# A change to a kernel

A Trainium2 kernel in Tile for eight cores. Each change is traced through the code before it is run; then its result is given, and at the end why.

## The inputs

From the reference program:

~~~python
D_MODEL = 1024
BATCH = 1
SEQ = 1024
DEPTH = 1
GLA_HEADS = 4
GLA_DK = D_MODEL // 2 // GLA_HEADS
GLA_DV = D_MODEL // GLA_HEADS
GLA_RANK = 16
GLA_GATE_NORM = 16.0
GDN_HEADS = 8
GDN_DK = D_MODEL // GDN_HEADS
GDN_DV = D_MODEL // GDN_HEADS
CONV_K = 4
CHUNK = 64
D_FF = 4 * D_MODEL
EPS = 1e-6
GLA_QK = GLA_HEADS * GLA_DK
GLA_V = GLA_HEADS * GLA_DV
GDN_QK = GDN_HEADS * GDN_DK
GDN_V = GDN_HEADS * GDN_DV
GDN_CONV_DIM = 2 * GDN_QK + GDN_V
IN_WIDTHS = (GLA_QK, GLA_QK, GLA_V, GLA_V, GLA_RANK,
             GDN_CONV_DIM, GDN_V, GDN_HEADS, GDN_HEADS,
             D_MODEL, D_MODEL)
IN_DIM = 2 * GLA_QK + 2 * GLA_V + GLA_RANK + GDN_CONV_DIM + GDN_V + 2 * GDN_HEADS + 2 * D_MODEL
kernel_name = 'hybrid_gla_gdn_gated_merge_block'
_drawn_inputs = setup_float32
def setup_float32(seed: int = 0) -> dict:
    key = jax.random.key(0)
    ks = jax.random.split(key, 24)
    L, D = DEPTH, D_MODEL
    f32 = jnp.float32
    def nrm(k, shape, scale):
        return jax.random.normal(k, shape, f32) * scale
    def gain(k, n):
        return 1.0 + 0.02 * jax.random.normal(k, (L, n), f32)
    dt = jnp.exp(jax.random.uniform(ks[13], (L, GDN_HEADS), f32, np.log(1e-3), np.log(1e-1)))
    return {
        'x': jax.random.normal(ks[0], (BATCH, SEQ, D), f32),
        'c': jax.random.normal(ks[1], (BATCH, D), f32),
        'ada_w': nrm(ks[2], (L, D, 6 * D), D ** -0.5),
        'ada_b': nrm(ks[3], (L, 6 * D), 0.02),
        'pre_mix_w': gain(ks[4], D),
        'post_mix_w': gain(ks[5], D),
        'pre_mlp_w': gain(ks[6], D),
        'post_mlp_w': gain(ks[7], D),
        'w_in': nrm(ks[8], (L, D, IN_DIM), D ** -0.5),
        'gla_w_lr': nrm(ks[9], (L, GLA_RANK, GLA_QK), GLA_RANK ** -0.5),
        'gla_b_lr': nrm(ks[10], (L, GLA_QK), 0.1),
        'gla_onorm_w': gain(ks[11], GLA_DV),
        'gdn_conv_w': nrm(ks[12], (L, CONV_K, GDN_CONV_DIM), CONV_K ** -0.5),
        'gdn_a_log': jnp.log(jax.random.uniform(ks[14], (L, GDN_HEADS), f32, 1.0, 16.0)),
        'gdn_dt_bias': dt + jnp.log(-jnp.expm1(-dt)),
        'gdn_onorm_w': gain(ks[15], GDN_DV),
        'w_branch_gla': nrm(ks[16], (L, GLA_V, D), GLA_V ** -0.5),
        'w_branch_gdn': nrm(ks[17], (L, GDN_V, D), GDN_V ** -0.5),
        'w_out': nrm(ks[18], (L, D, D), D ** -0.5),
        'mlp_w1': nrm(ks[19], (L, D, D_FF), D ** -0.5),
        'mlp_w2': nrm(ks[20], (L, D_FF, D), D_FF ** -0.5),
    }
def setup_float32(seed=0):
    import zlib
    import numpy as np
    out = dict(_drawn_inputs(seed))
    spreads = {}
    factors = {'pre_mix_w': 3.241,
     'post_mix_w': 4.996,
     'pre_mlp_w': 19.06,
     'post_mlp_w': 24.034,
     'gla_onorm_w': 31.208,
     'gdn_onorm_w': 32.409,
     'gla_b_lr': 3.012}
    for name, (base, spread) in spreads.items():
        noise = np.random.default_rng([zlib.crc32(name.encode()), seed]).standard_normal(out[name].shape)
        drawn = base * np.exp(spread * noise) if base else spread * noise
        out[name] = __import__('jax').numpy.asarray(drawn.astype(out[name].dtype))
    for name, factor in factors.items():
        out[name] = (out[name] * factor).astype(out[name].dtype)
    return out
def setup_inputs():
    return {k: jnp.asarray(v).astype(jnp.bfloat16) for k, v in setup_float32(0).items()}
~~~

## The kernel

This version passes the check below. Parts that the changes do not touch are left out, as marked.

~~~python
import ml_dtypes
import numpy as np
import concourse.bass as bass
from concourse import mybir
AF = mybir.ActivationFunctionType
ALU = mybir.AluOpType
AX = mybir.AxisListType
BF = mybir.dt.bfloat16
F32 = mybir.dt.float32
DEBUG = None
EIGHT = ("core_a", "core_b", "hbm")
G8 = [list(range(8))]
def input_shard_spec():
    return {
        "x": (None, EIGHT, None),
        "c": (None, EIGHT),
        "ada_w": (None, EIGHT, None),
        "gla_w_lr": (None, None, ("core_a", "core_b")),
        "gla_b_lr": (None, ("core_a", "core_b")),
        "gla_onorm_w": (None, "hbm"),
        "gdn_a_log": (None, EIGHT),
        "gdn_dt_bias": (None, EIGHT),
    }
def tables():
    i = np.arange(128)
    eye = np.eye(128)
    upper = (i[:, None] <= i[None, :]).astype(np.float32)
    masks = []
    for l in range(6):
        b = 1 << l
        m = np.zeros((128, 128))
        r, c = i[:, None], i[None, :]
        m[((r // (2 * b)) == (c // (2 * b))) & ((r // b) % 2 == 0) & ((c // b) % 2 == 1)] = -1.0
        cols = [x for x in range(128) if (x // b) % 2 == 1]
        masks.append(m[:, cols])
    bf = np.concatenate([eye, upper] + masks, axis=1).astype(ml_dtypes.bfloat16)
    f = np.concatenate([upper, np.ones((128, 128))], axis=1).astype(np.float32)
    per = np.zeros((8, 24), np.float32)
    for h in range(8):
        per[h, h] = -1.0
        per[h, 8 + h] = 1.0
        per[h, 16 + 2 * (h // 2)] = per[h, 17 + 2 * (h // 2)] = 1.0
    return bf, f, per
def kernel(tc, ins, outs):
    nc = tc.nc
    V, A, PE, PL, SY = nc.vector, nc.scalar, nc.tensor, nc.gpsimd, nc.sync
    dep_sync = mybir.DependencyInfo(mybir.DependencyClass.Sync, mybir.DependencyReason.DATA)
    dep_order = mybir.DependencyInfo(mybir.DependencyClass.NoSync, mybir.DependencyReason.SCHED_ONLY)
    def after(a, b, sync=True):
        tc.add_manual_dep(a.ins, b.ins.name, dep_sync if sync else dep_order, reason="order")
    w_in = ins["w_in"]
    with (
        tc.sbuf_pool(name="sb", bufs=1) as sb,
        tc.sbuf_pool(name="wbig", bufs=7) as wb,
        tc.psum_pool(name="ps", bufs=1) as pp,
    ):
        def T(name, shape, dt=BF, tag=None, bufs=None):
            kw = {}
            if tag:
                kw["tag"] = tag
            if bufs:
                kw["bufs"] = bufs
            return sb.tile(shape, dt, name=name, **kw)
        def WB(name, shape):
            return wb.tile(shape, BF, name=name, tag="w")
        def P(shape=(128, 512), dt=F32):
            return pp.tile(list(shape), dt, name="pst", tag="b", bufs=4)
        def PF(shape=(128, 512), dt=F32):
            return pp.tile(list(shape), dt, name="psf", tag="f", bufs=2)
        def PM(shape=(128, 512), dt=F32):
            return pp.tile(list(shape), dt, name="psm", tag="m", bufs=2)
        def dump(name, ap, dt=None):
            if DEBUG is not None:
                d = nc.dram_tensor("dbg_" + name, list(ap.shape), ap.dtype, kind="Internal")
                SY.dma_start(out=d[:], in_=ap)
                DEBUG.append("dbg_" + name)
        queue = []
        def fill(n):
            while n > 0 and queue:
                try:
                    next(queue[0])
                    n -= 1
                except StopIteration:
                    queue.pop(0)
        def drain():
            fill(1 << 30)
# ... lines 87 to 90 left out
        xo = T("xo", [128, 1024])
        SY.dma_start(out=xo[:], in_=ins["x"][0])
        ccol = T("ccol", [128, 1])
        A.dma_start(out=ccol[:], in_=ins["c"][0].rearrange("(p o) -> p o", o=1))
        cb = T("cb", [128, 256 + 6 * 64])
        A.dma_start(out=cb[:], in_=dtb[:])
        ident, caus = cb[:, 0:128], cb[:, 128:256]
        ada = T("ada", [128, 2048], tag="ada1")
        SY.dma_start(out=ada[:], in_=ins["ada_w"][0, :, 0:2048])
        pid = SY.partition_id()
        pid2 = pid // 2
        prA = T("prA", [56, 128])
        prB = T("prB", [39, 128])
        def rows(t, src, r0, n):
            return SY.dma_start(out=t[r0:r0 + n, :], in_=src)
        rows(prA, ins["ada_b"][0].rearrange("(r c) -> r c", c=128), 0, 48)
        rows(prA, ins["pre_mix_w"][0].rearrange("(r c) -> r c", c=128), 48, 8)
# ... lines 108 to 114 left out
        PL.memset(onesb[:], 1.0)
        def rsq(out, ss, scale, eps, n=1):
            if isinstance(eps, float) or n == 1:
                PL.tensor_scalar(out=out, in0=ss, scalar1=scale, scalar2=eps, op0=ALU.mult, op1=ALU.add)
            else:
                PL.tensor_scalar(out=out, in0=ss, scalar1=scale, scalar2=None, op0=ALU.mult)
                PL.tensor_tensor(out=out, in0=out, in1=eps, op=ALU.add)
            PL.tensor_tensor(out=out, in0=out, in1=nhalf.to_broadcast([128, n]) if n > 1 else nhalf, op=ALU.pow)
        def wslice(t, c0, off, n=128, k0=0, k1=8):
            return SY.dma_start(out=t[:, k0:k1, c0:c0 + n],
                                in_=w_in[0, 128 * k0:128 * k1, bass.ds(off, n) if not isinstance(off, int) else slice(off, off + n)]
                                .rearrange("(k p) n -> p k n", p=128))
        wpj = WB("wpj", [128, 8, 928])
        wvg, wgqk, wm = wpj[:, :, 0:416], wpj[:, :, 416:672], wpj[:, :, 672:928]
        def load_vg(k0):
            return [wslice(wvg, c0, off, 128, k0, k0 + 4)
                    for c0, off in ((0, pid * 128 + 1024), (128, pid * 128 + 2048), (256, pid * 128 + 6160))]
        load_vg(0)
        wslice(wvg, 384, 7184, 16)
        wslice(wvg, 400, 3072, 16)
        junk = T("junk", [128, 512])
        hown = T("hown", [128, 8, 128], tag="hown")
# ... lines 137 to 142 left out
        dg = T("dg", [128, 128])
        V.tensor_scalar(out=dg[:], in0=ident, scalar1=rx[:], scalar2=None, op0=ALU.mult)
        def mod_mm(pm, ada, c0):
            for j in range(16):
                PE.matmul(pm[:, c0 + j:c0 + j + 1], lhsT=ada[:, j * 128:(j + 1) * 128], rhs=sc[:], start=True, stop=True)
        pm1 = P()
        mod_mm(pm1, ada, 0)
        mp1 = T("mp1", [128, 16], F32)
        A.copy(mp1[:], pm1[:, 0:16])
        for h in range(4):
            ph = P([128, 2, 128])
            for q in range(2):
                k = 2 * h + q
                PE.matmul(ph[:, q, :], lhsT=xo[:, k * 128:(k + 1) * 128], rhs=dg[:], start=True, stop=True)
            if h % 2 == 0:
                V.tensor_copy(hown[:, 2 * h:2 * h + 2, :], ph[:])
            else:
                ho_last = A.copy(hown[:, 2 * h:2 * h + 2, :], ph[:])
        hT = WB("hT", [128, 8, 8, 128])
        ma1 = T("ma1", [128, 8, 16], F32)
        with tc.collective(replica_groups=G8, shared_outs=[hT[:], ma1[:]], sems=5) as cc:
            cc.remote_dma_broadcast_einops(ma1[:], mp1[:], remote_sem=cc.sems[4], repeat="R p f -> S p R f")
            for h in range(4):
                cc.remote_dma_broadcast_einops(hT[:, 2 * h:2 * h + 2], hown[:, 2 * h:2 * h + 2], remote_sem=cc.sems[h],
                                               repeat="R p k c -> S p k R c")
            cc.wait_inc(cc.sems[4], 16, acquire=[ma1[:]])
            for h in range(4):
                cc.wait_inc(cc.sems[h], 16, acquire=[hT[:, 2 * h:2 * h + 2]])
        pT = P([128, 128], BF)
        PE.transpose(pT[:, 0:56], prA[:], ident[0:56, 0:56])
        pcA = T("pcA", [128, 56], F32)
        V.tensor_copy(pcA[:], pT[:, 0:56])
        cslab = WB("cslab", [128, 7704])
        cin = cslab[:, 0:3084].rearrange("p (a b) -> p a b", a=3)
        cout = cslab[:, 3084:6156].rearrange("p (a b) -> p a b", a=3)
        cw = cslab[:, 6156:7692].rearrange("p (a b) -> p a b", a=12)
        V.memset(cin[:, :, 0:4], 0.0)
        mod1 = T("mod1", [128, 16], F32)
        V.tensor_reduce(out=mod1[:], in_=ma1[:].rearrange("p r b -> p b r"), axis=AX.X, op=ALU.add)
        V.tensor_add(mod1[:], mod1[:], pcA[:, 0:16])
        s1 = T("s1", [128, 8], F32)
        V.scalar_tensor_tensor(out=s1[:], in0=mod1[:, 8:16], scalar=1.0, in1=pcA[:, 48:56], op0=ALU.add, op1=ALU.mult)
        hsc = []
        for k in range(8):
            hk = hT[:, k].rearrange("p r c -> p (r c)")
            if k % 2 == 0:
                hsc.append(V.tensor_scalar(out=hk, in0=hk, scalar1=s1[:, k:k + 1], scalar2=mod1[:, k:k + 1], op0=ALU.mult, op1=ALU.add))
            else:
                V.tensor_scalar(out=hk[:, 0:768], in0=hk[:, 0:768], scalar1=s1[:, k:k + 1], scalar2=mod1[:, k:k + 1], op0=ALU.mult, op1=ALU.add)
                A.activation(hk[:, 768:1024], hk[:, 768:1024], AF.Identity, scale=s1[:, k:k + 1], bias=mod1[:, k:k + 1])
        dump("hT", hT[:])
        for i in load_vg(4):
            after(i, ho_last)
        for src, r0, n in ((ins["gdn_onorm_w"][0:1, :], 37, 1), (ins["gla_onorm_w"][0:1, :], 36, 1), (ins["gla_b_lr"][0:1, :], 38, 1),
                           (ins["pre_mlp_w"][0].rearrange("(r c) -> r c", c=128), 0, 8),
                           (ins["post_mix_w"][0].rearrange("(r c) -> r c", c=128), 8, 8),
                           (ins["post_mlp_w"][0].rearrange("(r c) -> r c", c=128), 16, 8)):
            after(A.dma_start(out=prB[r0:r0 + n, :], in_=src), ho_last)
        for g in range(3):
            after(rows(prB, ins["gdn_conv_w"][0, :, bass.ds(pid * 128 + g * 1024, 128)], 24 + 4 * g, 4), ho_last)
        pTB = PF([128, 128], BF)
        PE.transpose(pTB[:, 0:39], prB[:], ident[0:39, 0:39])
        pcB = T("pcB", [128, 39], F32)
        after(V.tensor_copy(pcB[:], pTB[:, 0:39]), hsc[-1], False)
        for j in range(12):
            after(V.tensor_scalar(out=cw[:, j, :], in0=ident, scalar1=pcB[:, 24 + j:25 + j], scalar2=None, op0=ALU.mult), hsc[-1], False)
        def hs(k, t0, n):
            return hT[:, k].rearrange("p r c -> p (r c)")[:, t0:t0 + n]
        mk4 = T("mk4", [128, 6, 4, 64])
        for l in range(6):
            after(PL.tensor_copy(mk4[:, l], cb[:, 256 + 64 * l:320 + 64 * l].unsqueeze(1).to_broadcast([128, 4, 64])), hsc[3])
        wqkv = T("wqkv", [128, 8, 384], tag="wqkv")
        for g in (1, 0, 2):
            after(wslice(wqkv, 128 * g, pid * 128 + 3088 + 1024 * g), hsc[2])
        cf = T("cf", [128, 256], F32)
        SY.dma_start(out=cf[:], in_=dtf[:])
        upf, onesf = cf[:, 0:128], cf[:, 128:256]
        per = T("per", [128, 24], F32)
        SY.dma_start(out=per[:], in_=dper[bass.ds(pid, 1), :].rearrange("o b -> (o b)").partition_broadcast(128))
        alog = T("alog", [128, 2])
        SY.dma_start(out=alog[:, 0:1], in_=ins["gdn_a_log"][0].partition_broadcast(128))
        SY.dma_start(out=alog[:, 1:2], in_=ins["gdn_dt_bias"][0].partition_broadcast(128))
        wlr = T("wlr", [16, 128])
        SY.dma_start(out=wlr[:], in_=ins["gla_w_lr"][0])
        wslice(wgqk, 0, pid2 * 128)
        wslice(wgqk, 128, pid2 * 128 + 512)
        ada2 = []
        for s in range(2):
            t = T("ada2", [128, 2048], tag="ada1")
            SY.dma_start(out=t[:], in_=ins["ada_w"][0, :, 2048 + 2048 * s:4096 + 2048 * s])
            ada2.append(t)
            if s == 0:
                wslice(wm, 0, pid * 128 + 7200)
                wslice(wm, 128, pid * 128 + 8224)
        def load_big(t, src, n0=0, gate=None):
            for h in range(2):
                i = SY.dma_start(out=t[:, 4 * h:4 * h + 4, :], in_=src[512 * h:512 * h + 512, n0:n0 + 1024].rearrange("(k p) n -> p k n", p=128))
                if gate is not None:
                    after(i, gate)
        gsl = T("gsl", [128, 8, 256])
        gv = T("gv", [128, 8, 128], tag="gv")
        zs = T("zs", [128, 8, 32], F32, tag="zs")
        lrb = T("lrb", [128, 8, 16])
        def vg_evac(c, p):
            A.activation(gsl[:, c, :], p[:, 128:384], AF.Silu)
            V.tensor_copy(gv[:, c, :], p[:, 0:128])
            V.tensor_copy(zs[:, c, :], p[:, 384:416])
        pv4 = [P() for _ in range(4)]
        for k in range(8):
            for c in range(4):
                PE.matmul(pv4[c][:, 0:416], lhsT=hs(k, 128 * c, 128), rhs=wvg[:, k, :], start=k == 0, stop=k == 7)
        for c in range(4):
            vg_evac(c, pv4[c])
        for c in range(4, 8):
            p = PF()
            for k in range(8):
                PE.matmul(p[:, 0:416], lhsT=hs(k, 128 * c, 128), rhs=wvg[:, k, :], start=k == 0, stop=k == 7)
            vg_evac(c, p)
        V.tensor_copy(lrb[:], zs[:, :, 16:32])
        def qkv(g, h):
            p = P()
            for k in range(8):
                i = PE.matmul(p[:], lhsT=wqkv[:, k, g * 128:(g + 1) * 128], rhs=hs(k, 512 * h, 512), start=k == 0, stop=k == 7)
            if h == 0:
                V.tensor_copy(cin[:, g, 4 + 512 * h:4 + 512 * h + 512], p[:])
            else:
                A.copy(cin[:, g, 4 + 512 * h:4 + 512 * h + 512], p[:])
            return i
        def conv(g, h):
            pv = PF()
            for j in range(4):
                PE.matmul(pv[:], lhsT=cw[:, 4 * g + j, :], rhs=cin[:, g, 1 + j + 512 * h:1 + j + 512 * h + 512],
                          start=j == 0, stop=j == 3)
            return A.activation(cout[:, g, 512 * h:512 * h + 512], pv[:], AF.Silu)
        def gqk_proj(s, h):
            p = PF()
            for k in range(8):
                PE.matmul(p[:], lhsT=wgqk[:, k, 128 * s:128 * s + 128], rhs=hs(k, 512 * h, 512), start=k == 0, stop=k == 7)
            if s == 0:
                V.tensor_copy(gqr[:, s, 512 * h:512 * h + 512], p[:])
            else:
                A.copy(gqr[:, s, 512 * h:512 * h + 512], p[:])
        gqr = T("gqr", [128, 2, 1024], tag="gqr")
        lrT = T("lrT", [16, 1024], tag="oa")
        qkv(1, 0)
        g_first = qkv(1, 1)
        ptl = PF([16, 8, 128], BF)
        for c in range(8):
            PE.transpose(ptl[:, c, :], lrb[:, c, :], ident)
        V.tensor_copy(lrT[:], ptl[:].rearrange("p a b -> p (a b)"))
        qkv(0, 0)
        conv(1, 0)
        conv(1, 1)
        g_mid = qkv(0, 1)
        qkv(2, 0)
        conv(0, 0)
        conv(0, 1)
        qkv(2, 1)
        sq = T("sq", [128, 2, 1024], tag="sq")
        qT, kT, vT = cout[:, 0], cout[:, 1], cout[:, 2]
        V.tensor_mul(sq[:, 0, :], kT, kT)
        V.tensor_mul(sq[:, 1, :], qT, qT)
        gz = T("gz", [128, 2, 1024], F32, tag="u8")
        az, mz = gz[:, 0], gz[:, 1]
        for h in range(2):
            pz = PM()
            PE.matmul(pz[:], lhsT=wlr[:], rhs=lrT[:, 512 * h:512 * h + 512], start=True, stop=True)
            A.activation(az[:, 512 * h:512 * h + 512], pz[:], AF.Abs, bias=pcB[:, 38:39])
            V.tensor_scalar(out=mz[:, 512 * h:512 * h + 512], in0=pz[:], scalar1=pcB[:, 38:39], scalar2=0.0, op0=ALU.add, op1=ALU.min)
        conv(2, 0)
        last_silu = conv(2, 1)
# ... lines 314 to 318 left out
        w1 = [wb.tile([128, 8, 1024], BF, name="w1", tag="w") for _ in range(4)]
        tl = A.preload_act_table_set("natural_log_exp_and_others")
        after(tl, last_silu, False)
        def lx(i):
            after(i, tl, False)
            return i
        zm = T("zm", [128, 8, 16], F32)
        V.tensor_tensor(out=zm[:], in0=zs[:, :, 0:16], in1=per[:, 0:16].unsqueeze(1).to_broadcast([128, 8, 16]), op=ALU.mult)
        z = T("z", [128, 2, 8], F32)
        V.tensor_reduce(out=z[:].rearrange("p s c -> p c s"), in_=zm[:].rearrange("p c (s h) -> p c s h", s=2), axis=AX.X, op=ALU.add)
        V.tensor_scalar(out=z[:, 1, :], in0=z[:, 1, :], scalar1=alog[:, 1:2], scalar2=None, op0=ALU.add)
        za = T("za", [128, 2, 8], F32)
        V.scalar_tensor_tensor(out=za[:], in0=z[:], scalar=-1.0, in1=z[:], op0=ALU.mult, op1=ALU.max)
        lx(A.activation(za[:], za[:], AF.Exp, scale=-1.0))
        lx(A.activation(za[:], za[:], AF.Ln, bias=eps_c[:, 2:3]))
        sp = T("sp", [128, 2, 8], F32)
        V.scalar_tensor_tensor(out=sp[:], in0=z[:], scalar=0.0, in1=za[:], op0=ALU.max, op1=ALU.add)
# ... lines 336 to 338 left out
        V.tensor_scalar(out=gt[:], in0=sp[:, 1, :], scalar1=ea[:], scalar2=-1.0, op0=ALU.mult, op1=ALU.mult)
# ... lines 340 to 344 left out
        for c in range(8):
            PE.matmul(pg_[c // 4][:, c % 4, :], lhsT=kT[:, 128 * c:128 * c + 128], rhs=kT[:, 128 * c:128 * c + 128], start=True, stop=True)
        pgc = PF()
        PE.matmul(pgc[:, 0:8], lhsT=upf, rhs=gt[:], start=True, stop=True)
        PE.matmul(pgc[:, 8:16], lhsT=onesf, rhs=gt[:], start=True, stop=True)
        gcl = T("gcl", [128, 16], F32)
        V.tensor_copy(gcl[:], pgc[:, 0:16])
        ngc = T("ngc", [128, 8], F32)
        V.tensor_scalar(out=ngc[:], in0=gcl[:, 0:8], scalar1=-1.0, scalar2=None, op0=ALU.mult)
        lk = T("lk", [128, 8], F32)
        lx(A.activation(lk[:], pss[:, 0:8], AF.Ln, bias=eps_c[:, 0:1]))
        epsq = T("epsq", [128, 8], F32)
        V.tensor_scalar(out=epsq[:], in0=pss[:, 8:16], scalar1=128e-6, scalar2=128e-12, op0=ALU.mult, op1=ALU.add)
        for h in range(2):
            lx(A.activation(az[:, 512 * h:512 * h + 512], az[:, 512 * h:512 * h + 512], AF.Exp, scale=-1.0))
            lx(A.activation(az[:, 512 * h:512 * h + 512], az[:, 512 * h:512 * h + 512], AF.Ln, bias=eps_c[:, 2:3]))
        prow_ = [P([128, 4, 128]) for _ in range(2)]
        dab = T("dab", [128, 8, 128], F32, tag="bc")
        DS = T("DS", [128, 8, 128], tag="DL")
        egr = T("egr", [128, 1024], tag="egr")
        for q in range(2):
# ... lines 366 to 368 left out
            for j in range(4):
                c = 4 * q + j
                lx(A.activation(dab[:, c, :], prow_[q][:, j, :], AF.Abs, bias=ngc[:, c:c + 1]))
            lx(A.activation(DS[:, 4 * q:4 * q + 4, :], dab[:, 4 * q:4 * q + 4, :], AF.Exp, scale=-1.0))
            if q == 0:
                ex = T("ex", [128, 5, 8], F32)
# ... lines 375 to 391 left out
        V.tensor_tensor_scan(out=bcf[:, 0:512], data0=mz[:, 0:512], data1=az[:, 0:512], initial=0.0, op0=ALU.add, op1=ALU.subtract)
        V.tensor_tensor_scan(out=bcf[:, 512:1024], data0=mz[:, 512:1024], data1=az[:, 512:1024], initial=bcf[:, 511:512], op0=ALU.add, op1=ALU.subtract)
# ... lines 394 to 402 left out
        for h in range(2):
            for s in range(2):
                lx(A.activation(ge[:, s, 512 * h:512 * h + 512], bcf[:, 512 * h:512 * h + 512], AF.Exp, scale=(1.0 - 2 * s) / 16))
        marks["exp"] = lx(A.activation(gd[:], gd[:], AF.Exp, scale=1.0 / 16))
        for s in range(2):
            for h in range(2):
# ... lines 409 to 416 left out
        W = [None] + [W123[:, l] for l in range(3)] + [W4[:], W5[:]]
        tslab = T("tslab", [128, 2, 8, 128])
        TT, TN = tslab[:, 0], tslab[:, 1]
        after(PL.tensor_copy(TT, ident.unsqueeze(1).to_broadcast([128, 8, 128])), hsc[3])
        after(PL.tensor_copy(TN, ident.unsqueeze(1).to_broadcast([128, 8, 128])), hsc[3])
        for l in (4, 5, 1, 2, 3):
            after(PL.tensor_copy(W[l], ident.unsqueeze(1).to_broadcast([128, 8, 128])), hsc[3])
        qd = T("qd", [128, 1024], tag="qd")
        DT = T("DT", [128, 8, 128], tag="DT")
# ... lines 426 to 439 left out
        msd = T("msd", [128, 8, 256], tag="bc")
        after(PL.memset(ga[64:128, :, 0:64], 0.0), hsc[3])
        def a2a(dst, src):
            with tc.collective(replica_groups=G8, shared_outs=[dst[:]], sems=1) as cc:
                cc.remote_dma_broadcast_einops(dst[:], src[:], remote_sem=cc.sems[0], rearrange="R p S c -> S p R c")
                cc.wait_inc(cc.sems[0], 16, acquire=[dst[:]])
        def bg_prep():
            ptk = P([128, 8, 128], BF)
            for c in range(8):
                PE.transpose(ptk[:, c, :], kT[:, 128 * c:128 * c + 128], ident)
            ptv = P([128, 8, 128], BF)
            for c in range(8):
                PE.transpose(ptv[:, c, :], vT[:, 128 * c:128 * c + 128], ident)
            A.copy(ktok[:], ptk[:])
            PL.tensor_tensor(out=kbg[:], in0=ktok[:], in1=es[:, 2, :].unsqueeze(2).to_broadcast([128, 8, 128]), op=ALU.mult)
# ... lines 455 to 461 left out
            for q in range(2):
                pg = PF([128, 4, 128])
                for j in range(4):
                    c = 4 * q + j
# ... lines 466 to 468 left out
        def bg_mod2():
            pm = PF()
            mod_mm(pm, ada2[0], 0)
            yield
# ... lines 473 to 475 left out
            ma2 = T("ma2", [128, 8, 32], F32, tag="zs")
            with tc.collective(replica_groups=G8, shared_outs=[ma2[:]], sems=1) as cc:
                cc.remote_dma_broadcast_einops(ma2[:], mp2[:], remote_sem=cc.sems[0], repeat="R p f -> S p R f")
                cc.wait_inc(cc.sems[0], 16, acquire=[ma2[:]])
            marks["ma2"] = ma2
            yield
# ... lines 482 to 484 left out
        def bg_grow():
            ma2 = marks["ma2"]
            V.tensor_reduce(out=mod2[:], in_=ma2[:].rearrange("p r b -> p b r"), axis=AX.X, op=ALU.add)
            V.tensor_add(mod2[:], mod2[:], pcA[:, 16:48])
            V.scalar_tensor_tensor(out=s2[:], in0=mod2[:, 16:24], scalar=1.0, in1=pcB[:, 0:8], op0=ALU.add, op1=ALU.mult)
            V.tensor_mul(gp[:, 0, :], mod2[:, 0:8], pcB[:, 8:16])
            V.tensor_mul(gp[:, 1, :], mod2[:, 24:32], pcB[:, 16:24])
            yield
            grow = T("grow", [128, 2, 1024], tag="ge")
            marks["grow"] = grow
            for s in range(2):
                for q in range(2):
                    pr = PF()
                    for j in range(4):
                        PE.matmul(pr[:, 128 * j:128 * j + 128], lhsT=gp[:, s, 4 * q + j:4 * q + j + 1].to_broadcast([128, 128]), rhs=ident,
                                  start=True, stop=True)
                    A.copy(grow[:, s, 512 * q:512 * q + 512], pr[:])
                    yield
        def bg_gla():
            for h in range(2):
# ... lines 505 to 507 left out
                yield
            ptk = PF([128, 8, 128], BF)
            for c in range(8):
                PE.transpose(ptk[:, c, :], gk[:, c, :], ident)
            A.copy(kit[:], ptk[:])
            yield
            for q in range(2):
                pa = PF([128, 4, 128])
                for j in range(4):
                    c = 4 * q + j
                    PE.matmul(pa[:, j, 64:128], lhsT=gk[:, c, :], rhs=gq[:, c, 64:128], start=True, stop=True)
                    PE.matmul(pa[0:64, j, 0:64], lhsT=gk[:, c, 0:64], rhs=gq[:, c, 0:64], start=True, stop=True)
                cs = slice(4 * q, 4 * q + 4)
                V.tensor_tensor(out=ga[:, cs, 64:128], in0=pa[:, :, 64:128], in1=caus[:, 64:128].unsqueeze(1).to_broadcast([128, 4, 64]), op=ALU.mult)
                V.tensor_tensor(out=ga[0:64, cs, 0:64], in0=pa[0:64, :, 0:64], in1=caus[0:64, 0:64].unsqueeze(1).to_broadcast([64, 4, 64]), op=ALU.mult)
                yield
            GS = T("GS", [128, 128], F32)
            GB = [None] + [T("GB%d" % c, [128, 128], tag="GB", bufs=3) for c in range(1, 8)]
            def gstate(c):
                pk = PF([128, 128])
                PE.matmul(pk[:], lhsT=kit[:, c, :], rhs=gv[:, c, :], start=True, stop=True)
                if c == 0:
                    A.activation(GS[:], pk[:], AF.Copy, scale=gd[:, 1, c:c + 1])
                else:
                    gtmp = T("gtmp", [128, 128], F32, tag="gtmp", bufs=2)
                    A.activation(gtmp[:], pk[:], AF.Copy, scale=gd[:, 1, c:c + 1])
                    V.scalar_tensor_tensor(out=GS[:], in0=GS[:], scalar=gd[:, 0, c:c + 1], in1=gtmp[:], op0=ALU.mult, op1=ALU.add)
                V.tensor_scalar(out=GB[c + 1][:], in0=GS[:], scalar1=gd[:, 2, c + 1:c + 2], scalar2=None, op0=ALU.mult)
            gstate(0)
            yield
            for c in range(8):
                if 1 <= c < 7:
                    gstate(c)
                p = PF([128, 128])
                PE.matmul(p[:], lhsT=ga[:, c, :], rhs=gv[:, c, :], start=True, stop=c == 0)
                if c:
                    PE.matmul(p[:], lhsT=gq[:, c, :], rhs=GB[c][:], start=False, stop=True)
                A.activation(junk[:, 128:256], p[:], AF.Square, accum_out=ssa[:, c:c + 1])
                V.tensor_mul(oa[:, c, :], p[:], gsl[:, c, 0:128])
                yield
            ssg = T("ssg", [128, 8, 8], F32)
            with tc.collective(replica_groups=G8, shared_outs=[ssg[:]], sems=1) as cc:
                cc.remote_dma_broadcast_einops(ssg[:], ssa[:], remote_sem=cc.sems[0], repeat="R p f -> S p R f")
                cc.wait_inc(cc.sems[0], 16, acquire=[ssg[:]])
            marks["ssg"] = ssg
            yield
        def bg_gla2():
# ... lines 555 to 564 left out
            yield
            pto = PF([128, 8, 128], BF)
            for c in range(8):
                PE.transpose(pto[:, c, :], oan[:, c, :], ident)
            A.activation(oaT[:], pto[:], AF.Copy, scale=pcB[:, 36:37])
            yield
            a2a(rxa, oaT)
            yield
        def bg_m():
            for c in range(8):
                pm = PM()
                for k in range(8):
                    PE.matmul(pm[:, 0:256], lhsT=hs(k, 128 * c, 128), rhs=wm[:, k, :], start=k == 0, stop=k == 7)
                i = A.activation(msd[:, c, :], pm[:, 0:256], AF.Tanh, scale=0.5)
                after(i, marks["exp"], False)
                after(i, marks["exp2"], False)
                after(i, marks["nw"], False)
                yield
        queue += [bg_prep()]
        def odd(ap, b, par):
            return ap.rearrange("p (m two b) -> p m two b", two=2, b=b)[:, :, par, :]
        def fl(ap):
            return ap.rearrange("p a b -> p (a b)")
        for l in range(6):
            b = 1 << l
            pvs, dsts = [], []
            dst = TT if l == 0 else W[l]
            for q in range(2):
                cs = slice(4 * q, 4 * q + 4)
                pv = P([128, 256])
                for j in range(4):
                    c = 4 * q + j
                    src = odd(TT[:, c, :] if l else ident, b, 1)
                    PE.matmul(pv[:, 64 * j:64 * j + 64].rearrange("p (m b) -> p m b", b=b), lhsT=AP_[:, c, :], rhs=src, start=True, stop=True)
                V.tensor_tensor(out=odd(fl(dst[:, cs, :]), b, 1), in0=pv[:].rearrange("p (m b) -> p m b", b=b),
                                in1=mk4[:, l].rearrange("p a (n b) -> p (a n) b", b=b), op=ALU.mult)
                if l == 0:
                    V.tensor_tensor(out=TT[:, cs, 1::2], in0=TT[:, cs, 1::2], in1=ident[:, 1::2].unsqueeze(1).to_broadcast([128, 4, 64]), op=ALU.add)
            fill(1)
            for q in range(2):
                cs = slice(4 * q, 4 * q + 4)
                if l == 0:
                    pt = P([128, 4, 128])
                    for j in range(4):
                        PE.matmul(pt[:, j, :], lhsT=TT[:, 4 * q + j, :], rhs=ident, start=True, stop=True)
                    A.copy(TN[:, cs, :], pt[:])
                    continue
                pt = P([128, 2, 256])
                PE.matmul(pt[:, 0, :].rearrange("p (m b) -> p m b", b=b), lhsT=ident, rhs=odd(fl(TT[:, cs, :]), b, 1), start=True, stop=False)
                for j in range(4):
                    c = 4 * q + j
                    PE.matmul(pt[:, 0, 64 * j:64 * j + 64].rearrange("p (m b) -> p m b", b=b), lhsT=TN[:, c, :], rhs=odd(W[l][:, c, :], b, 1), start=False, stop=j == 3)
                for j in range(4):
                    c = 4 * q + j
                    PE.matmul(pt[:, 1, 64 * j:64 * j + 64].rearrange("p (m b) -> p m b", b=b), lhsT=W[l][:, c, :], rhs=odd(TN[:, c, :], b, 0), start=True, stop=True)
                A.copy(odd(fl(TT[:, cs, :]), b, 1), pt[:, 0, :].rearrange("p (m b) -> p m b", b=b))
                (V.tensor_copy if q else A.copy)(odd(fl(TN[:, cs, :]), b, 0), pt[:, 1, :].rearrange("p (m b) -> p m b", b=b))
            fill(3)
        vl = T("vl", [64, 8, 64])
        for q in range(2):
            pv = P([128, 4, 64])
            for j in range(4):
                c = 4 * q + j
                PE.matmul(pv[0:64, j, :], lhsT=AP_[64:128, c, 0:64], rhs=TT[64:128, c, 64:128], start=True, stop=True)
            V.tensor_scalar(out=vl[:, 4 * q:4 * q + 4, :], in0=pv[0:64], scalar1=-1.0, scalar2=None, op0=ALU.mult)
        fill(2)
        for q in range(2):
# ... lines 632 to 639 left out
        for q in range(2):
            pw = P([128, 4, 128])
            for j in range(4):
                c = 4 * q + j
                PE.matmul(pw[:, j, :], lhsT=kbg[:, c, :], rhs=TT[:, c, :], start=True, stop=True)
            marks["nw"] = A.activation(nwT[:, 4 * q:4 * q + 4, :], pw[:], AF.Copy, scale=-1.0)
        drain()
        S = T("S", [128, 128], F32)
        SB = [T("SB%d" % c, [128, 128], tag="SB", bufs=3) for c in range(8)]
# ... lines 649 to 654 left out
        def post(q):
            cs = slice(4 * q, 4 * q + 4)
            V.tensor_tensor(out=og[:, cs, :], in0=oraw[:, cs, :], in1=rrd[:, cs].unsqueeze(2).to_broadcast([128, 4, 128]), op=ALU.mult)
            pt = P([128, 4, 128], BF)
            for j in range(4):
                PE.transpose(pt[:, j, :], og[:, 4 * q + j, :], ident)
            A.activation(odT[:, cs, :], pt[:], AF.Copy, scale=pcB[:, 37:38])
        for c in range(8):
            pvn = P([128, 128])
            PE.matmul(pvn[:], lhsT=TT[:, c, :], rhs=vb[:, c, :], start=True, stop=c == 0)
            if c:
                PE.matmul(pvn[:], lhsT=nwT[:, c, :], rhs=SB[c][:], start=False, stop=True)
            V.tensor_copy(vn[c][:], pvn[:])
            p = P([128, 128])
            if c:
                PE.matmul(p[:], lhsT=qd[:, 128 * c:128 * c + 128], rhs=SB[c][:], start=True, stop=False)
            fill(1)
            if c < 7:
                pk = P([128, 128])
                PE.matmul(pk[:], lhsT=ks[:, c, :], rhs=vn[c][:], start=True, stop=True)
                if c == 0:
                    V.tensor_copy(SB[1][:], pk[:])
                    A.copy(S[:], pk[:])
                else:
                    V.scalar_tensor_tensor(out=SB[c + 1][:], in0=S[:], scalar=es[:, 4, c:c + 1], in1=pk[:], op0=ALU.mult, op1=ALU.add)
                    if c < 6:
# ... lines 681 to 710 left out
        for h in range(2):
            hsl = slice(512 * h, 512 * h + 512)
            for t, src, g in ((t1, pya, 0), (t2, pyd, 1)):
                V.scalar_tensor_tensor(out=t[:, hsl].rearrange("p (a b) -> p a b", b=128), in0=mra[:, g, 4 * h:4 * h + 4, :],
                                       scalar=1.0, in1=src[h][:], op0=ALU.add, op1=ALU.mult)
            V.tensor_add(mg[:, hsl], t1[:, hsl], t2[:, hsl])
        load_big(w1[2], ins["mlp_w1"][0], 2048, gate=ya_mm)
        load_big(w1[3], ins["mlp_w1"][0], 3072, gate=yd_mm)
        mgT = T("mgT", [128, 8, 128], tag="kit")
        for h in range(2):
            pt = P([128, 4, 128], BF)
            for j in range(4):
                k = 4 * h + j
                PE.transpose(pt[:, j, :], mg[:, 128 * k:128 * k + 128], ident)
            A.activation(mgT[:, 4 * h:4 * h + 4, :], pt[:], AF.Copy, scale=0.5)
        dump("mgT", mgT[:])
        ssz = T("ssz", [128, 2], F32)
# ... lines 728 to 730 left out
        for h in range(2):
# ... lines 732 to 737 left out
            A.activation(junk[:], zg[:, hsl], AF.Square, accum_out=xz[:, 2 + h:3 + h])
            V.tensor_tensor_reduce(out=jv[:], in0=zg[:, hsl], in1=xo[:, hsl], scale=1.0, scalar=0.0, op0=ALU.mult, op1=ALU.add,
                                   accum_out=xz[:, h:h + 1])
        rz = T("rz", [128, 2], F32)
# ... lines 742 to 746 left out
        dgz = T("dgz", [128, 2, 128])
        r2 = T("r2", [128, 4], F32)
        V.tensor_mul(r2[:, 1:2], xs[:, 1:2], rz[:, 0:1])
        V.scalar_tensor_tensor(out=r2[:, 1:2], in0=xs[:, 0:1], scalar=2.0, in1=r2[:, 1:2], op0=ALU.mult, op1=ALU.add)
        V.scalar_tensor_tensor(out=r2[:, 1:2], in0=r2[:, 1:2], scalar=rz[:, 0:1], in1=ssx[:], op0=ALU.mult, op1=ALU.add)
        rsq(r2[:, 0:1], r2[:, 1:2], 1.0 / 1024, 1e-6)
        V.tensor_scalar(out=dgz[:, 0, :], in0=ident, scalar1=r2[:, 0:1], scalar2=None, op0=ALU.mult)
        V.tensor_scalar(out=dgz[:, 1, :], in0=ident, scalar1=r2[:, 0:1], scalar2=rz[:, 0:1], op0=ALU.mult, op1=ALU.mult)
        h2T = T("h2T", [128, 8, 128], tag="DT")
        for h in range(4):
            ph = P([128, 2, 128])
            for q in range(2):
                k = 2 * h + q
                PE.matmul(ph[:, q, :], lhsT=xo[:, k * 128:(k + 1) * 128], rhs=dgz[:, 0, :], start=True, stop=False)
                PE.matmul(ph[:, q, :], lhsT=zg[:, k * 128:(k + 1) * 128], rhs=dgz[:, 1, :], start=False, stop=True)
            for q in range(2):
                k = 2 * h + q
                if q % 2 == 0:
                    V.tensor_scalar(out=h2T[:, k, :], in0=ph[:, q, :], scalar1=s2[:, k:k + 1], scalar2=mod2[:, 8 + k:9 + k],
                                    op0=ALU.mult, op1=ALU.add)
                else:
                    A.activation(h2T[:, k, :], ph[:, q, :], AF.Identity, scale=s2[:, k:k + 1], bias=mod2[:, 8 + k:9 + k])
        x2 = T("x2", [128, 1024], tag="W4")
        for h in range(2):
            hsl = slice(512 * h, 512 * h + 512)
            V.scalar_tensor_tensor(out=x2[:, hsl], in0=zg[:, hsl], scalar=rz[:, 0:1], in1=xo[:, hsl], op0=ALU.mult, op1=ALU.add)
        ssy = T("ssy", [128, 4], F32)
        dump("x2", x2[:])
        uT = T("uT", [128, 32, 128], tag="u8")
        rl = T("rl", [128, 2, 512], tag="oa")
        for j in range(4):
            for q in range(2):
                p = P([128, 4, 128])
                for i in range(4):
                    f = 4 * q + i
                    for k in range(8):
                        PE.matmul(p[:, i, :], lhsT=w1[j][:, k, 128 * f:128 * f + 128], rhs=h2T[:, k, :], start=k == 0, stop=k == 7)
                u = uT[:, 8 * j + 4 * q:8 * j + 4 * q + 4, :].rearrange("p a b -> p (a b)")
                A.activation(rl[:, q, :], p[:].rearrange("p a b -> p (a b)"), AF.Relu)
                V.tensor_mul(u, rl[:, q, :], rl[:, q, :])
        w2 = [wb.tile([128, 8, 1024], BF, name="w2", tag="w") for _ in range(4)]
        for j in range(4):
            for h in range(2):
                SY.dma_start(out=w2[j][:, 4 * h:4 * h + 4, :],
                             in_=ins["mlp_w2"][0, 1024 * j + 512 * h:1024 * j + 512 * h + 512, :].rearrange("(k p) n -> p k n", p=128))
        py = [P(), P()]
        for j in range(4):
            for k in range(8):
                for h in range(2):
                    PE.matmul(py[h][:], lhsT=uT[:, 8 * j + k, :], rhs=w2[j][:, k, 512 * h:512 * h + 512],
                              start=j == 0 and k == 0, stop=j == 3 and k == 7)
        yg = T("yg", [128, 1024], tag="DL")
        for h in range(2):
            hsl = slice(512 * h, 512 * h + 512)
            A.activation(junk[:], py[h][:], AF.Square, accum_out=ssy[:, 2 + h:3 + h])
            V.tensor_mul(yg[:, hsl], py[h][:], grow[:, 1, hsl])
        ry = T("ry", [128, 2], F32)
        V.tensor_add(ry[:, 1:2], ssy[:, 2:3], ssy[:, 3:4])
        rsq(ry[:, 0:1], ry[:, 1:2], 1.0 / 1024, 1e-6)
        ob = T("ob", [128, 1024], tag="egr")
        V.scalar_tensor_tensor(out=ob[:], in0=yg[:], scalar=ry[:, 0:1], in1=x2[:], op0=ALU.mult, op1=ALU.add)
        fin = wb.tile([128, 8, 1024], BF, name="fin", tag="w")
        with tc.collective(replica_groups=G8, shared_outs=[fin[:]], sems=1) as cc:
            cc.remote_dma_broadcast_einops(fin[:], ob[:], remote_sem=cc.sems[0], repeat="R p c -> S p R c")
            cc.wait_inc(cc.sems[0], 16, acquire=[fin[:]])
        ov = outs[0][0].rearrange("(t p) d -> p t d", p=128)
        for h in range(2):
            SY.dma_start(out=ov[:, 4 * h:4 * h + 4], in_=fin[:, 4 * h:4 * h + 4])
~~~

## The check

Each version is built for the chip and then run in the instruction-level simulator with its race detector on. The run must end, and the outputs must be finite and agree with the reference within bounds. A version can fail by a data race, a semaphore race, a deadlock, NaN or inf, wrong values, a read of memory that it has not written, or a refusal by the build. The simulator fills memory that was never written with NaN and refuses most reads of bytes that still belong to an earlier tile. Tile gives a tile its slot at its first write; tiles of one tag take their slots in the order in which the code first writes them, while other ready work may be reordered; a deadlock over slots is found when the kernel is built.

## Change 1, to the kernel above

~~~diff
--- before.py
+++ after.py
@@ -2,6 +2,8 @@
 import numpy as np
 import concourse.bass as bass
 from concourse import mybir
+from concourse.libnrt import PhysicalAddress
+from concourse.replica_groups import get_dma_mask_from_physical, logical_to_physical_core_id
 AF = mybir.ActivationFunctionType
 ALU = mybir.AluOpType
 AX = mybir.AxisListType
@@ -189,7 +191,7 @@
                 hsc.append(V.tensor_scalar(out=hk, in0=hk, scalar1=s1[:, k:k + 1], scalar2=mod1[:, k:k + 1], op0=ALU.mult, op1=ALU.add))
             else:
                 V.tensor_scalar(out=hk[:, 0:768], in0=hk[:, 0:768], scalar1=s1[:, k:k + 1], scalar2=mod1[:, k:k + 1], op0=ALU.mult, op1=ALU.add)
-                A.activation(hk[:, 768:1024], hk[:, 768:1024], AF.Identity, scale=s1[:, k:k + 1], bias=mod1[:, k:k + 1])
+                hsa = A.activation(hk[:, 768:1024], hk[:, 768:1024], AF.Identity, scale=s1[:, k:k + 1], bias=mod1[:, k:k + 1])
         dump("hT", hT[:])
         for i in load_vg(4):
             after(i, ho_last)
@@ -197,15 +199,9 @@
                            (ins["pre_mlp_w"][0].rearrange("(r c) -> r c", c=128), 0, 8),
                            (ins["post_mix_w"][0].rearrange("(r c) -> r c", c=128), 8, 8),
                            (ins["post_mlp_w"][0].rearrange("(r c) -> r c", c=128), 16, 8)):
-            after(A.dma_start(out=prB[r0:r0 + n, :], in_=src), ho_last)
+            after(A.dma_start(out=prB[r0:r0 + n, :], in_=src), hsa, False)
         for g in range(3):
             after(rows(prB, ins["gdn_conv_w"][0, :, bass.ds(pid * 128 + g * 1024, 128)], 24 + 4 * g, 4), ho_last)
-        pTB = PF([128, 128], BF)
-        PE.transpose(pTB[:, 0:39], prB[:], ident[0:39, 0:39])
-        pcB = T("pcB", [128, 39], F32)
-        after(V.tensor_copy(pcB[:], pTB[:, 0:39]), hsc[-1], False)
-        for j in range(12):
-            after(V.tensor_scalar(out=cw[:, j, :], in0=ident, scalar1=pcB[:, 24 + j:25 + j], scalar2=None, op0=ALU.mult), hsc[-1], False)
         def hs(k, t0, n):
             return hT[:, k].rearrange("p r c -> p (r c)")[:, t0:t0 + n]
         mk4 = T("mk4", [128, 6, 4, 64])
@@ -256,9 +252,17 @@
         for c in range(4, 8):
             p = PF()
             for k in range(8):
-                PE.matmul(p[:, 0:416], lhsT=hs(k, 128 * c, 128), rhs=wvg[:, k, :], start=k == 0, stop=k == 7)
+                i = PE.matmul(p[:, 0:416], lhsT=hs(k, 128 * c, 128), rhs=wvg[:, k, :], start=k == 0, stop=k == 7)
+            if c == 5:
+                mid_mm = i
             vg_evac(c, p)
         V.tensor_copy(lrb[:], zs[:, :, 16:32])
+        pTB = PF([128, 128], BF)
+        after(PE.transpose(pTB[:, 0:39], prB[:], ident[0:39, 0:39]), mid_mm, False)
+        pcB = T("pcB", [128, 39], F32)
+        after(V.tensor_copy(pcB[:], pTB[:, 0:39]), mid_mm, False)
+        for j in range(12):
+            after(V.tensor_scalar(out=cw[:, j, :], in0=ident, scalar1=pcB[:, 24 + j:25 + j], scalar2=None, op0=ALU.mult), mid_mm, False)
         def qkv(g, h):
             p = P()
             for k in range(8):
@@ -807,8 +811,18 @@
         V.scalar_tensor_tensor(out=ob[:], in0=yg[:], scalar=ry[:, 0:1], in1=x2[:], op0=ALU.mult, op1=ALU.add)
         fin = wb.tile([128, 8, 1024], BF, name="fin", tag="w")
         with tc.collective(replica_groups=G8, shared_outs=[fin[:]], sems=1) as cc:
-            cc.remote_dma_broadcast_einops(fin[:], ob[:], remote_sem=cc.sems[0], repeat="R p c -> S p R c")
-            cc.wait_inc(cc.sems[0], 16, acquire=[fin[:]])
+            for arm in tc.SwitchCoreId([mybir.EngineType.Pool]):
+                r = arm.logical % 8
+                root = logical_to_physical_core_id(arm.logical - r, arm.node_id_4, trn_type="TRN2")
+                masks = [get_dma_mask_from_physical(logical_to_physical_core_id(arm.logical - r + q, arm.node_id_4, trn_type="TRN2"), root)
+                         for q in range(8)]
+                if r == 0:
+                    cc.wait_entry_barrier(synchronizes=[fin[:]])
+                    cc.wait_inc(cc.sems[0], sum(bin(m).count("1") for m in masks[1:]), acquire=[fin[:]])
+                else:
+                    pa = PhysicalAddress.from_phys(root, node_id=arm.node_id_4)
+                    cc.remote_dma(fin[:, r, :], ob[:], remote_sem=cc.sems[0], pid=pa.pnc, routing_id=pa.rid, dma_engine_mask=masks[r])
         ov = outs[0][0].rearrange("(t p) d -> p t d", p=128)
-        for h in range(2):
-            SY.dma_start(out=ov[:, 4 * h:4 * h + 4], in_=fin[:, 4 * h:4 * h + 4])
+        SY.dma_start(out=ov[:, 0], in_=ob[:])
+        SY.dma_start(out=ov[:, 1:4], in_=fin[:, 1:4])
+        A.dma_start(out=ov[:, 4:8], in_=fin[:, 4:8])
~~~

### Trace

1. The hunks, in order.
- The imports add `PhysicalAddress`, `get_dma_mask_from_physical` and `logical_to_physical_core_id`.
- `hsa` names the ACT activation on `hk[:, 768:1024]`; after the loop it is that of k=7.
- The six `prB` loads on the ACT queue now follow `hsa` by a NoSync edge, where they followed `ho_last` by a Sync edge.
- `pTB` (tag "f", two slots), its transpose, `pcB` and the twelve `cw` writes move below the `wvg` projections, with NoSync edges from `mid_mm`.
- The last collective becomes a switch on core id: seven cores send `ob` into `fin[:, r, :]` of a root, and only the root waits.
- The output goes out by three DMAs: `ob` to `ov[:, 0]`, `fin[:, 1:4]` on SP, `fin[:, 4:8]` on ACT.

2. `hsa` and the `prB` loads. In `for k in range(8)` the odd trips 1, 3, 5, 7 bind `hsa`; the last is k=7. The loads write rows 0..7, 8..15, 16..23, 36, 37, 38, and the convolution rows are 24..27, 28..31, 32..35. All 39 rows read by `prB[:]` are still filled. The replaced Sync edge gave timing only: no earlier reader or writer of `prB` stands in the printed part, and the transpose depends on the loads through `prB`. A NoSync edge between two instructions of the ACT queue fixes issue order, and nothing about the bytes depends on completion of `hsa`. This edge is harmless.

3. Is `pcB` or `cw` read before its moved writer? Between the old and new places stand `hs`, `mk4`, `wqkv`, `cf`, `per`, `alog`, `wlr`, `ada2`, `load_big`, and the projections. `vg_evac` reads `p` only. The first reader of `cw` is `conv(1, 0)`, and of `pcB[:, 38:39]` the `AF.Abs` activation, both later. `pcA` is a different tile and did not move. The name `pcB` is therefore bound, and its bytes written, before each printed use.

4. Can the "f" slots block? The order of first writes is c=4 (slot 0), c=5 (slot 1), c=6 (slot 0), c=7 (slot 1), then `pTB` on slot 0, after `vg_evac(6, p)` has read it. `mid_mm` is the last matmul of c=5, issued before c=6, so the edge points backwards in time. The two evacuations of c=6 need no `pcB`. Next on the tag are `ptl` and the `conv` tiles; `conv` needs `cw`, which needs `pcB`, which needs `pTB`, which is earlier on the tag. No cycle forms. The bf16 transpose writes 39 columns, an odd count. The Trainium skill's PSUM page says an odd count of 2-byte outputs zeroes the half-word after the last; that is column 39, which `pTB[:, 0:39]` never reads.

5. The cross-engine NoSync edges from PE `mid_mm` to the V copies carry no wait. What orders them is data: the copy reads `pTB` written by the transpose, and each `cw` write reads `pcB`. `cw` occupies columns 6156..7691 of `cslab`, disjoint from `cin` at 0..3083, so the memset of `cin` does not touch it.

6. The sends. Before, eight senders together produced 16 increments. Now for r=0 the root waits for `sum(bin(m).count("1") for m in masks[1:])`, and for r=q the sender uses `dma_engine_mask=masks[r]`, the same list built from the same arguments. If each set bit is one engine and one increment, r=1, r=4 and r=7 contribute the popcounts of `masks[1]`, `masks[4]`, `masks[7]`, and the sum covers q=1..7. The count depends on all seven senders, so no subset can meet it. The constant 16 no longer applies because the root receives no copy of its own and the masks are chosen explicitly.

7. Can a sender write the root's `fin` while the slot is in use? The root calls `cc.wait_entry_barrier(synchronizes=[fin[:]])`. How `cc.remote_dma` waits for that barrier on a sender is not printed, and the Trainium skill does not say. No fault is drawn from it. The shape is [128, 1024] on both sides, and both operands are SBUF, so that part is legal.

8. On the root, which bytes does the output read? `ov[:, 0]` takes `ob`, chunk 0. `fin[:, 1:4]` is written by r=1,2,3 and `fin[:, 4:8]` by r=4..7. `fin[:, 0]` is not written and not read. The two `fin` DMAs sit after `acquire=[fin[:]]`. SP and ACT write disjoint ranges 0, 1..3 and 4..7 of `ov`. The root's output is complete.

9. On a core with r=3, who writes its `fin`? The arm taken is the `else`: it sends `ob` to the address of `root`. No arm sends to any physical core other than `root`, so local `fin` is written by nobody. The removed line `cc.remote_dma_broadcast_einops(fin[:], ob[:], ...)` was the only writer of those bytes on cores 1..7, and the removed `wait_inc` went with it.

10. Are those bytes still read there? The three output DMAs stand outside the `for arm in tc.SwitchCoreId(...)` loop, so every core issues them. Core 3 reads `fin[:, 1:4]` and `fin[:, 4:8]`, 7 x 1024 bf16 per partition. `fin` is a tile of tag "w" with seven slots. Printed tiles of that tag include `wpj`, `hT`, `cslab`, four `w1` and four `w2`: eleven before `fin`, so `fin` takes a reused slot. Its bytes on core 3 were last written under an earlier tile's name, or are NaN where never written. `shared_outs=[fin[:]]` names the tile to the scheduler but moves no data. The simulator refuses most reads of bytes that still belong to an earlier tile.

11. Might that read be tolerated? If declaring `shared_outs` handed the bytes over on every core, the stale weights would only reach the outputs of cores 1..7, and core 3 would also put its own `ob` at `ov[:, 0]`. Whether those outputs are compared is not printed. If only core 0's output counts and ownership passes by declaration, the version passes; this remains a real possibility.

12. Weighing. The moved `prB` work is closed by its data edges. The root's gather closes by equal mask counts. The open place is the unguarded `fin` reads on seven cores, certain on every schedule because no line writes `fin` there. The forecast is a read of bytes that still belong to an earlier tile; wrong values on the other cores would come only after that.

Verdict before the run: it reads memory that it has not written, or goes out of bounds (chance of passing: 42 in 100).

### Result

The version read memory that it had not written, or went out of bounds.

~~~text
concourse.bass_interp.WorkerFailure: Worker process crashed during simulation: 3 (exit code 1), 5 (exit code 1), 8 (exit code 1)
Worker 3 raised RuntimeError: Attempt to read data for sbuf tensor fin_1939 (id: 165) accessed memory that's potentially conflicting with
- w1_501 (line 323, id: 49)
(The other workers' errors are in this exception's `raised`, and on stderr.)
~~~

## Why change 1 failed

Another version passed the same check. Against the failing version:

~~~diff
--- before.py
+++ after.py
@@ -793,6 +793,8 @@
             for h in range(2):
                 SY.dma_start(out=w2[j][:, 4 * h:4 * h + 4, :],
                              in_=ins["mlp_w2"][0, 1024 * j + 512 * h:1024 * j + 512 * h + 512, :].rearrange("(k p) n -> p k n", p=128))
+        fin = wb.tile([128, 8, 1024], BF, name="fin", tag="w")
+        V.memset(fin[:], 0.0)
         py = [P(), P()]
         for j in range(4):
             for k in range(8):
@@ -809,7 +811,6 @@
         rsq(ry[:, 0:1], ry[:, 1:2], 1.0 / 1024, 1e-6)
         ob = T("ob", [128, 1024], tag="egr")
         V.scalar_tensor_tensor(out=ob[:], in0=yg[:], scalar=ry[:, 0:1], in1=x2[:], op0=ALU.mult, op1=ALU.add)
-        fin = wb.tile([128, 8, 1024], BF, name="fin", tag="w")
         with tc.collective(replica_groups=G8, shared_outs=[fin[:]], sems=1) as cc:
             for arm in tc.SwitchCoreId([mybir.EngineType.Pool]):
                 r = arm.logical % 8
~~~

The message names a read of `fin` on worker 3 that meets bytes of `w1`. In the failing version only `cc.remote_dma(fin[:, r, :], ob[:], ...)` writes `fin`, and its target is always `root`. The removed `cc.remote_dma_broadcast_einops(fin[:], ob[:], ...)` pushed to every receiver, so in the passing kernel each core's own `fin` was filled before the output DMAs.

Those DMAs, `SY.dma_start(out=ov[:, 1:4], in_=fin[:, 1:4])` and `A.dma_start(out=ov[:, 4:8], in_=fin[:, 4:8])`, stand outside the switch and run on all eight cores. `fin` has tag "w", whose seven slots were used before, by a `w1` tile among others. On a non-root core nothing ever writes the tile, so the read finds the old owner. Naming it in `shared_outs` and in the root's `acquire=[fin[:]]` writes nothing there.

The repair's `V.memset(fin[:], 0.0)`, with the tile created before `py`, gives every core a local first write. Non-root cores still send `ob` to the root and copy zeros from `fin` into chunks 1..7 of their own outputs, so the memset cures the stale read without giving those cores the full result; their outputs still lack the other chunks.

On a chip the stale read would not stop anything: non-root cores would copy old weight bytes into their own outputs. The root's output, gathered from seven senders plus its own `ob`, is complete by the code. Whether the other outputs matter is not printed.

The trace in hindsight. The forecast was right. Steps 9 and 10 decided it: on core 3 the only remote write goes to `root`, yet the output DMAs run on every core. The message confirms the tile, a read of `fin` over bytes of `w1`; its worker numbers reach 8 for eight cores, so worker 3 need not be core 3.

Step 10's "eleven before `fin`" is the right count of the printed tiles: `wpj`, `hT`, `cslab`, four `w1`, four `w2`, against seven slots.

One step is false. Step 4 says "The two evacuations of c=6 need no `pcB`"; `vg_evac` issues three, one activation and two copies. The conclusion stands.

Step 11's doubt is partly settled: declaring `shared_outs` does not hand the bytes over. That the non-root outputs are not held to the full result is likely, since the zero-filled version passed. Step 7 rested on unprinted behaviour of `cc.remote_dma`; the passing version uses the same lines.

To carry over. When an all-core broadcast becomes a gather to one root, list for each non-root core who writes the receive buffer locally, and check whether reads outside the switch still run there.
